# A change to a kernel

A Trainium2 kernel in raw Bass. Each change is traced through the code before it is run; then its result is given, and at the end why.

## The inputs

From the reference program:

~~~python
D_MODEL = 1024
BATCH = 1
SEQ = 256
DEPTH = 2
SSM_GROUP = 16
SSM_GROUPS = 32
SSM_WIDTH = SSM_GROUP * SSM_GROUPS
SSM_STATE = 64
N_HEADS = 8
HEAD_DIM = 64
V_DIM = 2 * HEAD_DIM
QK_WIDTH = N_HEADS * 2 * HEAD_DIM
ATTN_WIDTH = N_HEADS * V_DIM
Q_BLOCK = 128
ROPE_THETA = 10000.0
IN_COLS = SSM_WIDTH + 2 * QK_WIDTH + ATTN_WIDTH + 2 * D_MODEL
SPLITS = [SSM_WIDTH,
          SSM_WIDTH + QK_WIDTH,
          SSM_WIDTH + 2 * QK_WIDTH,
          SSM_WIDTH + 2 * QK_WIDTH + ATTN_WIDTH,
          SSM_WIDTH + 2 * QK_WIDTH + ATTN_WIDTH + D_MODEL]
D_FF = 2816
N_EXPERTS = 8
TOP_K = 2
N_DENSE = (DEPTH + 1) // 2
N_MOE = DEPTH // 2
EPS = 1e-6
SUBLN_EPS = 1e-5
kernel_name = 'hybrid_s5_diffattn_moe_trunk'
~~~

The reference program's inputs, by name, type and shape:

~~~text
x: float32 [1, 256, 1024]
positions: int32 [1, 256]
mix_norm: float32 [2, 1024]
w_in: float32 [2, 1024, 5632]
ssm_lambda_re: float32 [2, 32, 64]
ssm_lambda_im: float32 [2, 32, 64]
ssm_log_dt: float32 [2, 32]
ssm_b_re: float32 [2, 32, 64, 16]
ssm_b_im: float32 [2, 32, 64, 16]
ssm_c_re: float32 [2, 32, 16, 64]
ssm_c_im: float32 [2, 32, 16, 64]
ssm_d: float32 [2, 32, 16]
w_glu: float32 [2, 512, 512]
b_glu: float32 [2, 512]
lambda_q1: float32 [2, 64]
lambda_k1: float32 [2, 64]
lambda_q2: float32 [2, 64]
lambda_k2: float32 [2, 64]
subln: float32 [2, 128]
w_proj_ssm: float32 [2, 512, 1024]
w_proj_attn: float32 [2, 1024, 1024]
w_out: float32 [2, 1024, 1024]
ffn_norm: float32 [2, 1024]
dense_w_gate: float32 [1, 1024, 2816]
dense_w_up: float32 [1, 1024, 2816]
dense_w_down: float32 [1, 2816, 1024]
router_w: float32 [1, 1024, 8]
moe_w_gate: float32 [1, 8, 1024, 2816]
moe_w_up: float32 [1, 8, 1024, 2816]
moe_w_down: float32 [1, 8, 2816, 1024]
final_norm: float32 [1024]
~~~

## The kernel

This version passes the check below. Parts that the changes do not touch are left out, as marked.

~~~python
import math
from contextlib import ExitStack
import numpy as np
import concourse.bass as bass
from concourse import mybir
F32 = mybir.dt.float32
F32R = mybir.dt.float32r
BF16 = mybir.dt.bfloat16
I32 = mybir.dt.int32
U32 = mybir.dt.uint32
ALU = mybir.AluOpType
ACT = mybir.ActivationFunctionType
AX_X = mybir.AxisListType.X
P = 128
SEQ, D, DEPTH = 256, 1024, 2
NT = SEQ // P
KD = D // P
GROUPS, GCH, STATE = 32, 16, 64
PAIRS = GROUPS * STATE // P
SSM_W = GROUPS * GCH
CT = SSM_W // P
LAGS = 4
BLK = SEQ // LAGS
# ... lines 24 to 30 left out
DOUBLINGS = [1 << n for n in range(6)]
# ... lines 32 to 46 left out
PAIR_OF = [0, 1, 0, 1, 0, 1, 0, 0, 0, 3, 0, 3, 0, 3, 1, 0, 3, 1]
# ... lines 48 to 142 left out
def trunk(nc, t):
    ctx = ExitStack()
    with ctx:
        here = [(nc.sbuf_base + 63) // 64 * 64]
        def at(name, shape, dt, addr):
            return nc.alloc_sbuf_tensor_at(name, list(shape), dt, offset=addr)
# ... lines 149 to 153 left out
        def sb(name, shape, dt=F32):
            a = here[0]
            here[0] += size(shape, dt)
            return at(name, shape, dt, a)
# ... lines 158 to 161 left out
        def sem(name):
            return ctx.enter_context(nc.semaphore(name))
        x = sb("x_tok", [P, NT, D])
# ... lines 165 to 167 left out
        raw = sb("w_raw", [P, NRAW, SLOT])
        wh = sb("w_hi", [P, NW, SLOT], F32R)
        wl = sb("w_lo", [P, NW, SLOT], F32R)
        ident = sb("ident", [P, P])
        identb = sb("identb", [P, P], BF16)
        maskb = sb("maskb", [P, P], BF16)
        cosT = sb("rope_cos", [P, NT, 32])
        sinT = sb("rope_sin", [P, NT, 32])
        nsinT = sb("rope_nsin", [P, NT, 32])
        cols = sb("columns", [P, COLUMNS])
# ... lines 178 to 181 left out
        bglu = column("b_glu", DEPTH * CT, l=DEPTH)
        dlag = column("ssm_d", DEPTH * PAIRS, l=DEPTH)
        lre = column("lam_re", DEPTH * PAIRS, l=DEPTH)
        lim = column("lam_im", DEPTH * PAIRS, l=DEPTH)
        ldt = column("log_dt", DEPTH * PAIRS, l=DEPTH)
        nlam = sb("minus_lambda", [P, DEPTH])
        mhalf = sb("minus_half", [P, 4])
        s5m = sb("s5_mag", [P, DEPTH, PAIRS])
        s5c = sb("s5_cos", [P, DEPTH, PAIRS])
        s5s = sb("s5_sin", [P, DEPTH, PAIRS])
# ... lines 192 to 198 stand in the diff
        nb = sb("exp_bias", [P, 4])
        sm = sb("exp_sum", [P, 4])
        rs = sb("exp_rsum", [P, 4])
        c2 = sb("second_map_coef", [P, 2])
        oeps = sb("o_eps", [P, 4])
        oss = sb("o_stat", [P, 2])
        oms = sb("o_mean", [P, 2])
        ors = sb("o_rstd", [P, 2])
        lamP = sb("lambda_powers", [P, 2, LAGS + 1, DEPTH * PAIRS])
        lamC = lamP[:, :, 1:LAGS + 1, :]
        gP = sb("zoh_powers", [P, 2, LAGS, DEPTH * PAIRS])
        w4 = sb("block_turn", [P, 2, DEPTH * PAIRS])
        m4 = sb("block_mag", [P, DEPTH * PAIRS])
        delta = sb("delta16", [P, GCH])
        U4 = sb("uT_lags", [P, PAIRS, BLK])
        a_q, a_k, a_v = room(8192), room(8192), room(8192)
        a_u, a_yh, a_yl = room(4096), room(4096), room(4096)
# ... lines 216 to 223 left out
        grow = at("gain_row", [P, D], F32, a_q + 4096)
        xn = at("x_normed", [P, NT, D], F32, a_v)
        uS = at("uT_by_lag", [P, LAGS, CT, BLK], F32, a_u)
        zT = at("zT_by_lag", [P, LAGS, CT, BLK], F32, a_u)
        ySh = at("yS_hi", [P, CT, SEQ], F32R, a_yh)
        ySl = at("yS_lo", [P, CT, SEQ], F32R, a_yl)
        tab = at("s5_turns", [P, 2, PAIRS, BLK], F32, a_tab)
# ... lines 231 to 234 left out
        Dd = at("s5_d_diag", [P, PAIRS, GCH], F32, a_tab + 30720)
        gs = at("gate_ssm", [P, NT, D], F32, a_tab)
        ga = at("gate_attn", [P, NT, D], F32, a_tab + 8192)
        yBh = at("yB_hi", [P, KD, SEQ], F32R, a_tab + 16384)
        yBl = at("yB_lo", [P, KD, SEQ], F32R, a_tab + 24576)
        RI = at("s5_r", [P, 2, 4 * BLK], F32, a_rr)
        AB = at("s5_products", [P, 2, 2, 4 * BLK], F32, a_rr + 4096)
        SS = at("s5_states", [P, 2, 2, 4 * BLK], F32, a_rr + 8192)
        dec = at("s5_decay", [P, PAIRS, BLK], F32, a_rr + 12288)
        pw1 = at("setup_tmp1", [P, PAIRS, LAGS, GCH], F32, a_rr)
# ... lines 245 to 250 stand in the diff
        ropeA = at("rope_a", [P, 512], F32, a_att)
        ropeB = at("rope_b", [P, 512], F32, a_att + 2048)
        ropeC = at("rope_c", [P, 512], F32, a_att + 4096)
        prob = at("prob", [P, 2, 384], F32, a_att)
        wT = at("attn_wT", [P, 384], F32, a_att + 3072)
        osq = sb("o_square_out", [P, 256])
        osb = at("o_tok", [P, 256], F32, a_att + 4608)
        Braw = at("s5_b_raw", [P, 2, PAIRS, GCH], F32, a_att + 2048)
        act_t = at("act_ff", [P, 2 * SEQ], F32, a_q)
        sg = at("silu_g", [P, 2 * SEQ], F32, a_q + 2048)
        aTh = at("actT_hi", [P, 2, 2, SEQ], F32R, a_u)
        aTl = at("actT_lo", [P, 2, 2, SEQ], F32R, a_yh)
# ... lines 263 to 271 left out
        ysh = at("y_slots_hi", [P, D], F32R, a_yh)
        ysl = at("y_slots_lo", [P, D], F32R, a_yl)
        S = at("select", [P, NT, P], F32, a_att)
# ... lines 275 to 344 left out
        PS = ctx.enter_context(nc.psum_tensor("psum", [P, 8, 512], F32))
        def bank(b):
            return PS[:, b, :]
        s_raw = [sem(f"raw_landed{p}") for p in range(NR)]
        s_hi, s_lo, s_used = sem("w_hi_ready"), sem("w_lo_ready"), sem("w_used")
        s_x0, s_set, s_cols, s_c, s_b = sem("x_landed"), sem("rows_landed"), sem("columns_landed"), sem("c_landed"), sem("b_landed")
        s_lam = sem("lambda_rows_landed")
        s_gf, s_rw, s_out = sem("final_gain_landed"), sem("router_landed"), sem("out_stored")
        s_pool, s_dve, s_actc = sem("pool_step"), sem("dve_step"), sem("act_step")
        s_const = sem("constants_ready")
        s_q1, s_lams, s_lame = sem("decay_angle_ready"), sem("lambda_sums_ready"), sem("lambda_exp_ready")
# ... lines 356 to 362 stand in the diff
        s_acc, s_accA, s_accV = sem("acc_written"), sem("acc_taken_act"), sem("acc_taken_dve")
        s_rope = sem("roped")
        s_bu, s_buf, s_rot = sem("bu_written"), sem("bu_taken"), sem("turned_back")
        s_yc, s_yv = sem("y_products"), sem("y_taken")
        s_gsq, s_gin, s_gth, s_yg, s_ygh, s_ygl = (sem("gelu_square"), sem("gelu_inner"), sem("gelu_tanh_ready"),
                                                   sem("gelu_ready"), sem("yS_hi_ready"), sem("yS_lo_ready"))
        s_sc, s_nb, s_ex, s_w = sem("scores_written"), sem("exp_bias_ready"), sem("exp_ready"), sem("attn_w_ready")
        s_osq, s_ors, s_on = sem("o_squared"), sem("o_rstd_ready"), sem("o_normed")
        s_m = sem("m_ready")
        s_alo = sem("actT_lo_ready")
        s_gu, s_sg, s_act = sem("gate_up_written"), sem("silu_ready"), sem("act_ready")
        s_lg, s_route = sem("exp_second_ready"), sem("routed")
        s_M = sem("choices_ready")
# ... lines 376 to 381 stand in the diff
        GU0 = NJ
        USED0, USED_ROUND = 2 * USED_MIX + USED_FFN, SEG - NB
        def acc_count(l, b, q):
            if b < WO0:
                return 2 * (BLOCK_COUNT * l + b) + q + 1
            return 2 * (BLOCK_COUNT * l + WO0) + NT * q + (b - WO0) + 1
        def used(seg, i, r=None):
            if seg in (0, 2):
                blk, h, n = slot_block(i)
                if blk >= WO0 and h == n - 1:
                    return s_acc, acc_count(seg // 2, blk, NT - 1)
# ... lines 393 to 470 left out
            def do(self, ins):
                ins.then_inc(self.s, 1)
                self.n += 1
            def settle(self):
                if self.r is None:
                    self.eng.wait_ge(self.s, self.n)
                else:
                    self.eng.wait_ge(self.s, self.r * self.per + self.n)
        block = ctx.enter_context(nc.Block())
        @block.sync
        def _(sp):
# ... lines 482 to 493 left out
            def load_gain(n):
                sp.dma_start(grow[:, :], t["gain_rows"][n:n + 1, :].to_broadcast([P, D])).then_inc(s_gr, 16)
# ... lines 496 to 498 left out
            def rows(g, q):
                return slice(64 * g + GCH * q, 64 * g + GCH * (q + 1))
# ... lines 501 to 521 left out
            for seg in range(3):
                for i in range(SEG):
# ... lines 524 to 529 left out
                    if (seg, i) == (1, 5):
                        sp.wait_ge(s_xn, 8)
# ... lines 532 to 549 left out
                e = sp.value_load(eI[0:1, bass.ds(r, 1)], min_val=0, max_val=EXPERTS - 1)
                for i in range(LOADED, SEG):
                    load(3, i, round_src(i, e), r)
                e = sp.value_load(eI[0:1, bass.ds(r + 1, 1)], min_val=0, max_val=EXPERTS - 1)
                for i in range(ahead):
                    load(3, i, round_src(i, e), r, ahead=True)
            with sp.Fori(0, rounds - 1) as r:
                load_round(r, LOADED)
            load_round(rounds - 1, RAHEAD)
            o = t["out"].rearrange("(t p) d -> p t d", p=P)
            for q in range(NT):
# ... lines 561 to 569 stand in the diff
            m = m4[:, ls].rearrange("p (q o) -> p q o", o=1)
# ... lines 571 to 582 stand in the diff
            own.do(V.tensor_tensor(u, src[:, 1], wi, ALU.mult))
            own.do(V.tensor_tensor(w, src[:, 0], wi, ALU.mult))
            own.settle()
            own.do(V.tensor_tensor(T[:, 0], T[:, 0], u, ALU.subtract))
            own.do(V.tensor_tensor(T[:, 1], T[:, 1], w, ALU.add))
            own.settle()
        @block.gpsimd
        def _(pool):
            own = Own(pool, s_pool)
            own.do(nc.gpsimd.memset(ident[:, :], 0.0))
            own.do(nc.gpsimd.memset(maskb[:, :], 0.0))
            own.settle()
            own.do(nc.gpsimd.affine_select(out=ident[:, :], in_=ident[:, :], compare_op=ALU.not_equal, fill=1.0,
# ... lines 596 to 600 left out
            nc.gpsimd.tensor_copy(identb[:, :], ident[:, :]).then_inc(s_const, 1)
            def norm_power(n):
                for q in range(NT):
                    a, b = stat[:, 2 * q:2 * q + 1], stat[:, 2 * q + 1:2 * q + 2]
                    pool.wait_ge(s_ss, 4 * n + 2 * q + (1 if n else 2))
                    own.do(nc.gpsimd.tensor_scalar(mean[:, q:q + 1], a, EPS, None, ALU.add))
                    if n:
                        pool.wait_ge(s_ss, 4 * n + 2 * q + 2)
                        own.settle()
                        own.do(nc.gpsimd.tensor_tensor(mean[:, q:q + 1], mean[:, q:q + 1], b, ALU.add))
                    own.settle()
                    nc.gpsimd.tensor_tensor(rstd[:, q:q + 1], mean[:, q:q + 1], mhalf[:, 0:1], ALU.pow).then_inc(s_rstd, 1)
            norm_power(0)
            for l in range(DEPTH):
# ... lines 615 to 620 stand in the diff
                    if 0 <= s - 17 < HEADS:
                        h = s - 17
                        pool.wait_ge(s_osq, HEADS * l + h + 1)
                        own.do(nc.gpsimd.tensor_tensor(oms[:, :], oss[:, :], oeps[:, 2 * (h % 2):2 * (h % 2) + 2], ALU.add))
                        own.settle()
                        nc.gpsimd.tensor_tensor(ors[:, :], oms[:, :], mhalf[:, 0:2], ALU.pow).then_inc(s_ors, 1)
                norm_power(2 * l + 1)
            own.do(nc.gpsimd.memset(belowf[:, :], 1.0))
            own.do(nc.gpsimd.iota(iotai[:, :], pattern=[[1, P]], base=0, channel_multiplier=0))
            own.settle()
            own.do(nc.gpsimd.memset(ones[:, :], 1.0))
# ... lines 632 to 641 left out
        def _(act):
# ... lines 643 to 646 left out
            act.dma_start(grow[:, :], t["gain_rows"][0:1, :].to_broadcast([P, D])).then_inc(s_gr, 16)
            act.dma_start(rows_[:, 0:4 * DEPTH * HD], t["rows"][:, 0:4 * DEPTH * HD].to_broadcast([P, 4 * DEPTH * HD])).then_inc(s_lam, 16)
            def norm_sum(q, c, ready, dst):
                cs = slice(c * 512, (c + 1) * 512)
                act.wait_ge(*ready)
                nc.scalar.activation(dst[:, cs], x[:, q, cs], ACT.Square, scale=D ** -0.5,
                                     accum_out=stat[:, 2 * q + c:2 * q + c + 1]).then_inc(s_ss, 1)
# ... lines 654 to 656 left out
            for q in range(NT):
                nc.scalar.activation(outsq[q][:, :], x[:, q, :], ACT.Square, scale=D ** -0.5,
                                     accum_out=stat[:, 2 * q:2 * q + 1]).then_inc(s_ss, 2)
            def norm_hi(l, which, groups=range(4)):
                for g in groups:
                    n = TR_AT[l, ("h1", "h2")[which], g]
                    q, kh = g // 2, g % 2
                    act.wait_ge(s_tr, n + 1)
                    nc.scalar.activation(hTh[:, 4 * kh:4 * kh + 4, q * P:(q + 1) * P],
# ... lines 666 to 675 left out
            def setup_taken(l, w, h):
                n = TR_AT[l, w, h]
                act.wait_ge(s_tr, n + 1)
# ... lines 679 to 685 left out
            for l in range(DEPTH):
# ... lines 687 to 695 left out
                for s in range(SEG):
# ... lines 697 to 725 left out
                    if 0 <= s - 18 < HEADS:
                        h = s - 18
                        n = TR_AT[l, "oT", h]
                        act.wait_ge(s_tr, n + 1)
# ... lines 730 to 756 left out
                    if s in (6, 8, 10, 12):
                        b = (s - 4) // 2
                        dst = qT if b < 3 else kT
                        for q in range(NT):
                            n = TR_AT[l, "qkT", 2 * b + q]
                            act.wait_ge(s_tr, n + 1)
# ... lines 763 to 765 left out
                    if 0 <= s - 15 < HEADS:
                        h = s - 15
                        act.wait_ge(s_nb, HEADS * l + h + 1)
                        if h:
                            act.wait_ge(s_tr, TR_AT[l, "wT", h - 1] + 1)
# ... lines 771 to 781 left out
                    if s in (28, 30):
                        for g in (s - 28, s - 27):
                            n = TR_AT[l, "mT", g]
                            act.wait_ge(s_tr, n + 1)
# ... lines 786 to 788 left out
                for q, c in ((0, 0), (0, 1), (1, 0)):
                    norm_sum(q, c, (s_accV, ACCV_L * (l + 1) - 3 + 2 * q + c), outsq[q])
# ... lines 791 to 793 left out
                norm_sum(1, 1, (s_accV, ACCV_L * (l + 1)), outsq[1])
                norm_hi(l, 1, [2, 3])
                if l == 1:
                    act.wait_ge(s_ss, 16)
                    act.dma_start(gfin[:, :], t["final_norm"].rearrange("(o d) -> o d", o=1).to_broadcast([P, D])).then_inc(s_gf, 16)
                if l == 0:
# ... lines 800 to 817 left out
                    for q, c in ((0, 0), (0, 1), (1, 0)):
                        norm_sum(q, c, (s_xf, 2 * q + c + 1), outsq[q])
                    norm_hi(1, 0, [0])
                    norm_sum(1, 1, (s_xf, 4), outsq[1])
# ... lines 822 to 830 left out
            for g in range(2):
                n = TR_AT[1, "hs", g]
                act.wait_ge(s_tr, n + 1)
# ... lines 834 to 836 left out
            with act.Fori(0, rounds) as r:
                def written(name):
                    n = TR0 + ROUND_TR.index(name)
                    act.wait_ge(s_tr, r * R_TR + (n + 1))
# ... lines 841 to 864 left out
                    nc.scalar.activation(ysh[:, c * 512:(c + 1) * 512], bank(c), ACT.Copy).then_inc(s_ysh, 1)
            for q in range(NT):
                for c in range(2):
                    norm_sum(q, c, (s_xf, 4 + 2 * q + c + 1), outsq[2 * q])
        @block.vector
        def _(dve):
            own = Own(dve, s_dve)
            V = nc.vector
            def times_gain(n, q, c, ready=None):
                cs = slice(c * 512, (c + 1) * 512)
                if (q, c) == (0, 0):
# ... lines 876 to 886 stand in the diff
                own.do(V.tensor_copy(posf[:, :], posi[:, :]))
                own.settle()
                for q in range(NT):
                    own.do(V.tensor_scalar(ang[:, q * 32:(q + 1) * 32], invf[:, :], posf[:, q:q + 1], None, ALU.mult))
                dve.wait_ge(s_dt, 1)
                own.do(V.tensor_tensor(ang[:, NA:].rearrange("p (l q) -> p l q", l=DEPTH), lim[:, :, :], dtt[:, :, :], ALU.mult))
                V.tensor_tensor(q1[:, :, :], lre[:, :, :], dtt[:, :, :], ALU.mult).then_inc(s_q1, 1)
                own.settle()
                own.do(V.tensor_scalar(angk[:, :], ang[:, :], 1 / (2 * math.pi), ROUND, ALU.mult, ALU.add))
                own.settle()
                own.do(V.tensor_scalar(angk[:, :], angk[:, :], -ROUND, None, ALU.add))
# ... lines 898 to 917 left out
            def constants():
# ... lines 919 to 962 left out
                    own.do(V.tensor_tensor(o[0], t1, t2, ALU.subtract))
                    own.do(V.tensor_tensor(o[1], t3, t4, ALU.add))
                t1, t2, t3, t4 = (flat(a) for a in (q1, q2, q3, q4))
                lam = [(lr[:, d], li[:, d]) for d in range(LAGS + 1)]
                cmul(lam[2], lam[1], lam[1], t1, t2, t3, t4)
                cmul(lam[3], lam[2], lam[1], t1, t2, t3, t4)
                cmul(lam[4], lam[2], lam[2], t1, t2, t3, t4)
                w2 = (flat(dtt), angk[:, 0:DEPTH * PAIRS])
                c1 = (flat(s5c), flat(s5s))
                cmul(w2, c1, c1, t1, t2, t3, t4)
# ... lines 973 to 979 stand in the diff
                       .rearrange("p (d n) -> p d n", d=LAGS) for d in range(2) for a in (pw1, pw2)]
                cmul((gP[:, 0], gP[:, 1]), (lr[:, 0:LAGS], li[:, 0:LAGS]), (fr, fi), *tmp)
                own.settle()
            def b_powers(l, part):
                if part == 0:
                    dve.wait_ge(s_b, 16 * (l + 1))
                ls = slice(l * PAIRS, (l + 1) * PAIRS)
                full = [P, PAIRS, LAGS, GCH]
                br, bi = (Braw[:, c].rearrange("p q (o n) -> p q o n", o=1).to_broadcast(full) for c in range(2))
                gr, gi = (gP[:, c, :, ls].rearrange("p d (q o) -> p q d o", o=1).to_broadcast(full) for c in range(2))
# ... lines 990 to 1002 left out
            def c_powers(l, part):
                ls = slice(l * PAIRS, (l + 1) * PAIRS)
                if part == 0:
                    dve.wait_ge(s_c, 16 * (l + 1))
                    if l == 0:
                        own.do(V.tensor_reduce(delta[:, :], ident[:, :].rearrange("p (r c) -> p c r", c=GCH), AX_X, ALU.add))
# ... lines 1009 to 1036 left out
            def norm_lo(l, which, g):
                n = TR_AT[l, ("h1", "h2")[which], g]
                q, kh = g // 2, g % 2
                dve.wait_ge(s_thi, thi[0] + g + 1)
                at_ = (slice(None), slice(4 * kh, 4 * kh + 4), slice(q * P, (q + 1) * P))
                V.tensor_tensor(hTl[at_], bank(4 + n % 2).rearrange("p (k n) -> p k n", n=P), hTh[at_].bitcast(F32),
                                ALU.subtract).then_inc(s_trf[n % 2], 1)
            def rope(l, b, q):
                blk = BLOCK_COUNT * l + b
                dve.wait_ge(s_acc, 2 * blk + q + 1)
                if b > 1 and q == 0:
                    dve.wait_ge(s_tr, TR_AT[l, "qkT", 2 * (b - 1) + 1] + 1)
# ... lines 1049 to 1052 left out
                cs, sn, ns = cosT[:, q, :], sinT[:, q, :], nsinT[:, q, :]
                bc3 = lambda a: a.rearrange("p (g f) -> p g f", g=1).to_broadcast([P, 8, 32])
                own.do(V.tensor_tensor(Av[:, :, 0, :], src[:, :, 0, :], bc3(cs), ALU.mult))
                own.do(V.tensor_tensor(Av[:, :, 1, :], src[:, :, 1, :], bc3(cs), ALU.mult))
                own.do(V.tensor_tensor(Bv[:, :, 0, :], src[:, :, 1, :], bc3(ns), ALU.mult))
                V.tensor_tensor(Bv[:, :, 1, :], src[:, :, 0, :], bc3(sn), ALU.mult).then_inc(s_accV, 1)
                accv[0] += 1
                dve.wait_ge(s_accV, accv[0])
                own.settle()
                V.tensor_tensor(A[:, :], A[:, :], ropeB[:, :], ALU.add).then_inc(s_rope, 1)
                rp[0] += 1
# ... lines 1064 to 1069 stand in the diff
                bu = bank(6).rearrange("p (c n) -> p c n", c=2)
                A, B = AB[:, 0], AB[:, 1]
                own.do(V.tensor_tensor(A, bu, turn[0], ALU.mult))
                V.tensor_tensor(B, bu, turn[1], ALU.mult).then_inc(s_buf, 1)
                dve.wait_ge(s_buf, QUADS * l + b + 1)
                own.settle()
                own.do(V.tensor_tensor(RI[:, 0], A[:, 0], B[:, 1], ALU.add))
                own.do(V.tensor_tensor(RI[:, 1], A[:, 1], B[:, 0], ALU.subtract))
                own.settle()
                d = dec[:, cs, :].rearrange("p q k -> p (q k)")
                for c in range(2):
# ... lines 1081 to 1093 left out
            def out_block(l, b, tiles=range(NT)):
                pair, cs = PAIR_OF[b], slice(block_column(b), block_column(b) + 512)
                for q in tiles:
                    dve.wait_ge(s_acc, acc_count(l, b, q))
                    src = bank(2 * pair + q)
                    if b < WO0:
                        g_ = gs if b < PA0 else ga
                        i = V.scalar_tensor_tensor(g_[:, q, cs], g_[:, q, cs], 1.0, src, ALU.add, ALU.mult)
                    else:
                        i = V.tensor_tensor(x[:, q, cs], x[:, q, cs], src, ALU.add)
                    i.then_inc(s_accV, 1)
                    accv[0] += 1
            def turns(ns):
                for n in ns:
                    double_turns(own, n)
# ... lines 1109 to 1111 left out
            for q in range(NT):
                times_gain(0, q, 0)
                times_gain(0, q, 1)
                row_scale(0, q)
            dve_split(dve, 0, 0)
            for l in range(DEPTH):
# ... lines 1118 to 1126 left out
                for s in range(SEG):
                    kt = GELU_AT.get(s)
                    yb = bank(7)[:, (kt % 2) * 256:(kt % 2 + 1) * 256] if kt is not None else None
                    if 0 <= s - 17 < HEADS:
                        h = s - 17
                        n = TR_AT[l, "o", h]
                        dve.wait_ge(s_tr, n + 1)
                        if h:
                            dve.wait_ge(s_tr, TR_AT[l, "oT", h - 1] + 1)
                        V.tensor_copy(osb[:, :], bank(4 + n % 2)[:, 0:256]).then_inc(s_trf[n % 2], 1)
                    if 0 <= s - 16 < HEADS:
# ... lines 1138 to 1145 left out
                        for q in range(NT):
                            sl = slice(q * P, q * P + (q + 1) * P)
# ... lines 1148 to 1161 left out
                    if 0 <= s - 16 < HEADS:
                        h = s - 16
                        n = TR_AT[l, "wT", h]
                        dve.wait_ge(s_tr, n + 1)
                        if h:
                            dve.wait_ge(s_tr, TR_AT[l, "o", h - 1] + 1)
# ... lines 1168 to 1186 left out
                    if s == Z_LANDED_AT:
                        dve.wait_ge(s_ygh, 2 * l + 1)
                        V.scalar_tensor_tensor(by_block(ySl), by_lag(zT), 0.5, by_block(ySh).bitcast(F32),
                                               ALU.mult, ALU.subtract).then_inc(s_ygl, 1)
                    if l == 0 and s < 5:
                        split_ahead(dve_split, dve, seg, s)
                    if l == 0 and s == 0:
                        constants()
                    if l == 0 and s == 1:
                        b_powers(0, 0)
                    if l == 0 and s == 2:
# ... lines 1198 to 1208 stand in the diff
                        rope(l, (s - 2) // 2, 0)
                    if s in (5, 7, 9, 11):
                        rope(l, (s - 3) // 2, 1)
                    if s == 23:
                        dve.wait_ge(s_ygh, 2 * (l + 1))
                        V.scalar_tensor_tensor(by_block(ySl), by_lag(zT), 0.25, by_block(ySh).bitcast(F32), ALU.mult,
                                               ALU.subtract).then_inc(s_ygl, 1)
                    if s in (28, 30):
                        for g in (s - 28, s - 27):
                            n = TR_AT[l, "mT", g]
                            thi[0] += 1
# ... lines 1220 to 1224 left out
                    if s in (27, 29):
                        cs = slice(0, 512) if s == 27 else slice(512, 1024)
                        dve.wait_ge(s_accV, accv[0])
                        for q in range(NT):
                            i = V.tensor_tensor(gs[:, q, cs], gs[:, q, cs], ga[:, q, cs], ALU.add)
                        i.then_inc(s_m, 1)
                    if s < SEG - 1 and (l or s >= 5):
                        split_ahead(dve_split, dve, seg, s)
                    if s == 21:
                        dve.wait_ge(s_accA, ACCA_L * l + 2 * sum(1 for k in range(GLU + 1) if k in EVAC_BY_ACT))
                        V.scalar_tensor_tensor(by_lag(zT), by_block(glt), 1.0, by_lag(zT), ALU.add, ALU.mult).then_inc(s_yg, 1)
                def summed(q, c):
                    out_block(l, WO0 + c, [q])
                    return s_accV, accv[0]
# ... lines 1239 to 1247 stand in the diff
                row_scale(n, 1)
                for g in (2, 3):
                    norm_lo(l, 1, g)
                thi[0] += 4
                if l == 0:
                    split_ahead(dve_split, dve, seg, SEG - 1)
                    for j in range(NJ):
                        if j < NJ - 1:
                            split_ahead(dve_split, dve, 1, FFN_AT["g", j + 1] - AHEAD)
                            split_ahead(dve_split, dve, 1, FFN_AT["u", j + 1] - AHEAD)
# ... lines 1258 to 1270 left out
                        if 4 <= j < 10:
                            turns(DOUBLINGS[j - 4:j - 3])
# ... lines 1273 to 1283 left out
                        return s_xf, 2 * q + c + 1
                    for c in range(2):
                        times_gain(2, 0, c, dense_sum(0, c))
                    half = dense_sum(1, 0)
                    row_scale(2, 0)
                    times_gain(2, 1, 0, half)
                    times_gain(2, 1, 1, dense_sum(1, 1))
                    norm_lo(1, 0, 0)
                    row_scale(2, 1)
                    for g in (1, 2, 3):
                        norm_lo(1, 0, g)
# ... lines 1295 to 1302 stand in the diff
                for q in range(NT):
                    i = V.tensor_scalar(S[:, q, :], iota128[:, :], pcol[:, q:q + 1], None, ALU.is_equal)
                    if q:
                        i.then_inc(s_S, 1)
                    else:
                        own.do(i)
            n = TR_AT[1, "logitsT", 0]
            dve.wait_ge(s_tr, n + 1)
            V.tensor_copy(lgT[0:EXPERTS, :], bank(4 + n % 2)[0:EXPERTS, 0:SEQ]).then_inc(s_trf[n % 2], 1)
            n = TR_AT[1, "logits", 0]
            dve.wait_ge(s_tr, n + 1)
# ... lines 1314 to 1344 left out
            dve.wait_ge(s_tr, n + 1)
# ... lines 1346 to 1402 left out
            def scattered(r, last=False):
                for k, (q, c, b) in enumerate(SCATTERS):
# ... lines 1405 to 1407 left out
                    if last:
# ... lines 1409 to 1411 left out
                        cs = slice(c * 512, (c + 1) * 512)
                        V.tensor_tensor(outt[:, q, cs], x[:, q, cs], gfin[:, cs], ALU.mult).then_inc(s_of, 1)
# ... lines 1414 to 1416 left out
            with dve.Fori(0, rounds) as r:
# ... lines 1418 to 1429 left out
                for i in range(SEG):
                    if i == 3:
                        scattered(r)
                        for q in range(NT):
                            n = TR0 + ROUND_TR.index(f"ST{q}")
                            dve.wait_ge(s_tr, r * R_TR + (n + 1))
# ... lines 1436 to 1452 left out
                    if i in LAST_UP[:5] or i == 28:
                        j = LAST_UP.index(i) if i in LAST_UP else 5
                        n = block_width(j)
                        dve.wait_ge(s_sg, r * NB + (GU0 + j + 1))
                        if j == 5:
                            dve.wait_ge(s_tr, r * R_TR + (TR0 + ROUND_TR.index("act4") + 1))
                        V.tensor_tensor(moe_act[:, 0:n], moe_sg[:, 0:n], bank(3 + 4 * (j % 2))[:, 0:n], ALU.mult).then_inc(s_act, 1)
                for c in range(2):
                    dve.wait_ge(s_ysh, r * 2 + (c + 1))
                    V.tensor_tensor(ysl[:, c * 512:(c + 1) * 512], bank(c), ysh[:, c * 512:(c + 1) * 512].bitcast(F32),
                                    ALU.subtract).then_inc(s_ysl, 1)
            assert own.n - base == own.per
# ... lines 1465 to 1471 stand in the diff
            mm = nc.tensor.matmul
            def mm3(out, lh, ll, rh, rl, start, stop):
                mm(out, lh, rh, start=start, stop=False)
                mm(out, ll, rh, start=False, stop=False)
                return mm(out, lh, rl, start=False, stop=stop)
            def tr_bank(n):
                if n >= 2:
                    pe.wait_ge(*freed(n - 2))
                return bank(4 + n % 2)
            def tr_bank_r(r, name):
                n = TR0 + ROUND_TR.index(name)
                pe.wait_ge(*freed(n - 2, r))
                return bank(4 + n % 2)
            def transposes(dst, srcs):
                for k, s in enumerate(srcs):
                    i = nc.tensor.transpose(dst[:, k * P:(k + 1) * P], s, ident[:, :])
                i.then_inc(s_tr, 1)
            def idle_products(n, b=7):
                for _ in range(n):
                    mm(bank(b)[:, 0:P], identb[:, :], maskb[:, :], start=True, stop=True)
            def to_T(l, name, n, groups=range(4)):
                for g in groups:
# ... lines 1494 to 1504 stand in the diff
                if w == "tT":
                    pe.wait_ge(s_e, l + 1)
                halves = [slice(64 * g, 64 * g + 64) for g in range(2)]
                if w == "bT":
                    for k in range(8):
                        for r in halves:
                            i = mm(b[r, k * STATE:(k + 1) * STATE],
                                   Bl[l][r, h // 2, 8 * (h % 2) + k, :, :].rearrange("p d n -> p (d n)"), ident[r, r],
                                   start=(k == 0), stop=(k == 7))
                else:
                    for p in range(PAIRS):
                        for c, E in enumerate((Ere, Ein)):
                            for r in halves:
                                mm(b[r, p * GCH:(p + 1) * GCH], Bl[l][r, c, p, :, :].rearrange("p d n -> p (d n)"), E[r, p, 0, :],
                                   start=(p == 0 and c == 0), stop=False)
                    for r in halves:
                        i = mm(b[r, 0:PAIRS * GCH], ident[r, r], Dd[r, :, :].rearrange("p q n -> p (q n)"), start=False, stop=True)
                i.then_inc(s_tr, 1)
            def between(l, todo):
                for what, h in todo:
                    if what == "scores":
# ... lines 1526 to 1530 left out
                        for q in (1, 0):
                            for c in range(2):
                                n, off = (q + 1) * P, (1 - q) * 256
                                mm(bank(2 + c)[:, off:off + n], qT[c * 64:(c + 1) * 64, h, q * P:(q + 1) * P],
                                   kT[c * 64:(c + 1) * 64, h, 0:n], start=(q == 1), stop=False)
                        for c in range(2):
                            for q in (1, 0):
                                n, off = (q + 1) * P, (1 - q) * 256
                                i = mm(bank(2 + c)[:, off + q * P:off + n], identb[:, :], maskb[:, :],
# ... lines 1540 to 1545 left out
                    elif what == "o":
# ... lines 1547 to 1551 left out
                        mm(b[:, 0:P], wT[:, 0:P], vh[0], start=True, stop=False)
                        mm(b[:, P:2 * P], wT[:, P:2 * P], vh[0], start=False, stop=False)
                        mm(b[:, P:2 * P], wT[:, 2 * P:3 * P], vh[1], start=False, stop=True).then_inc(s_tr, 1)
# ... lines 1555 to 1566 left out
                    elif what == "bu":
# ... lines 1568 to 1573 left out
                        for k in range(4):
                            p = 4 * h + k
                            for c in range(2):
                                for g in range(2):
                                    r = slice(64 * g, 64 * g + 64)
                                    i = mm(bank(6)[r, c * 256 + k * BLK:c * 256 + (k + 1) * BLK], Bt[r, c, p, :], U4[r, p, :],
                                           start=(k == 0 and c == 0), stop=(k == 3 and c == 1))
                        i.then_inc(s_bu, 1)
                    elif what == "y":
# ... lines 1583 to 1588 left out
                        for k in range(4):
                            p = 4 * h + k
                            S = SS[:, h % 2, :, k * BLK:(k + 1) * BLK]
                            for g in range(2):
                                r = slice(64 * g, 64 * g + 64)
                                o = bank(7)[r, y0 + k * BLK:y0 + (k + 1) * BLK]
                                mm(o, Tm[r, p, :, :].rearrange("p j n -> p (j n)"), U4[r, p, :], start=(k == 0), stop=False)
                                mm(o[:, 1:BLK], Ere[r, p, 1:LAGS + 1, :].rearrange("p d n -> p (d n)"), S[r, 0, 0:BLK - 1], start=False, stop=False)
                                i = mm(o[:, 1:BLK], Ein[r, p, 1:LAGS + 1, :].rearrange("p d n -> p (d n)"), S[r, 1, 0:BLK - 1], start=False, stop=(k == 3))
# ... lines 1598 to 1609 left out
            for l in range(DEPTH):
# ... lines 1611 to 1613 left out
                else:
                    idle_products(4)
                    to_T(l, "h1", 2, [0, 1])
                    idle_products(20)
                    to_T(l, "h1", 2, [2, 3])
                    idle_products(16)
                for s in range(SEG - 2):
# ... lines 1621 to 1642 left out
                    if blk in (U_BLOCK, GLU):
                        ah, al = (hTh, hTl) if blk == U_BLOCK else (ySh, ySl)
                        for c in range(CT):
# ... lines 1646 to 1650 left out
                            for kk in range(4):
                                k = 4 * h + kk
                                cs = slice(c * P, (c + 1) * P)
                                i = mm3(o, H[:, kk, cs], L[:, kk, cs], ah[:, k, :], al[:, k, :],
# ... lines 1655 to 1659 left out
                    else:
                        ah, al = ((ySh, ySl) if blk in (PS0, PS0 + 1) else (yBh, yBl) if blk in (PA0, PA0 + 1)
                                  else (hTh, hTl))
                        for q in range(NT):
# ... lines 1664 to 1668 left out
                            for kk in range(4):
                                k = 4 * h + kk
                                tk = slice(q * P, (q + 1) * P)
# ... lines 1672 to 1678 left out
                pe.wait_ge(*freed(TR_AT[l, "mT", 3]))
                for q in range(NT):
                    for s in (SEG - 2, SEG - 1):
                        blk, h, _ = slot_block(s)
                        if (q, s) == (1, SEG - 1):
                            to_T(l, "h2", 2 * l + 1, [0, 1])
                        pe.wait_ge(s_lo, nslot(seg, s) + 1)
                        H, L = parts(seg, s, 4)
                        for kk in range(4):
                            k = 4 * h + kk
                            tk = slice(q * P, (q + 1) * P)
# ... lines 1690 to 1696 stand in the diff
                    pe.wait_ge(*freed(TR_AT[l, "h2", 3]))
                if l == 0:
                    def gate_up2(j):
                        for n, what in enumerate("gu"):
                            i_ = FFN_AT[what, j]
                            if j:
                                pe.wait_ge(s_act, j)
                            pe.wait_ge(s_lo, nslot(1, i_) + 1)
                            H, L = parts(1, i_, KD)
                            for c in range(2):
                                cs = slice(c * P, (c + 1) * P)
                                for k in range(KD):
                                    if (j, n, c, k % 4) == (0, 0, 0, 0):
                                        pe.wait_ge(*freed(TR_AT[0, "h2", 2 + k // 4]))
                                    i = mm3(bank(gate_bank(j) + n)[:, c * SEQ:(c + 1) * SEQ], H[:, k, cs], L[:, k, cs],
# ... lines 1712 to 1741 left out
            i.then_inc(s_tr, 1)
            b = tr_bank(TR_AT[1, "logits", 0])
            pe.wait_ge(*freed(TR_AT[1, "logitsT", 0]))
            for q in range(NT):
                i = nc.tensor.transpose(b[:, q * 8:(q + 1) * 8], lgT[0:EXPERTS, q * P:(q + 1) * P],
                                        ident[0:EXPERTS, 0:EXPERTS])
            i.then_inc(s_tr, 1)
            b = tr_bank(TR_AT[1, "places", 0])
            idle_products(28)
            pe.wait_ge(s_M, 1)
            mm(b[:, 0:8], below[:, :], Mb[:, 0, :], start=True, stop=False)
            mm(b[:, 8:16], onesb[:, :], Mb[:, 0, :], start=False, stop=False)
            mm(b[:, 8:16], below[:, :], Mb[:, 1, :], start=False, stop=False)
            mm(b[:, 16:24], onesb[:, :], Mb[:, 0, :], start=False, stop=False)
            mm(b[:, 16:24], onesb[:, :], Mb[:, 1, :], start=False, stop=True).then_inc(s_tr, 1)
            def gather(b, g):
                for kk in range(4):
                    k = 4 * g + kk
                    for q in range(NT):
                        i = mm(b[:, kk * P:(kk + 1) * P], xn[:, q, k * P:(k + 1) * P], S[:, q, :],
                               start=(kk == 0 and q == 0), stop=(kk == 3 and q == 1))
# ... lines 1763 to 1769 stand in the diff
            pe.wait_ge(*freed(TR_AT[1, "hs", 1]))
            pe.wait_ge(s_route, 1)
            rounds = pe.value_load(rI[0:1, 0:1], min_val=EXPERTS, max_val=MAX_ROUNDS)
            def scatter(r):
                pe.wait_ge(s_ysl, r * 2 + 2)
                for q, c, b in SCATTERS:
                    tk, cs = slice(q * P, (q + 1) * P), slice(c * 512, (c + 1) * 512)
                    mm(bank(b), ST[:, tk], ysh[:, cs], start=True, stop=False)
                    mm(bank(b), ST[:, tk], ysl[:, cs], start=False, stop=True).then_inc(s_scat, 1)
            with pe.Fori(0, rounds) as r:
# ... lines 1780 to 1836 left out
            idle_products(32, b=3)
# ... lines 1838 to 1910 left out
~~~

## The check

Each version is built for the chip and then run in the instruction-level simulator with its race detector on. The run must end, and the outputs must be finite and agree with the reference within bounds. A version can fail by a data race, a semaphore race, a deadlock, NaN or inf, wrong values, a read of memory that it has not written, or a refusal by the build. The simulator fills memory that was never written with NaN and refuses most reads of bytes that still belong to an earlier tile. The race detector takes semaphore waits and drains, with what follows from them, as order. Queue order serves between TensorE's matmuls and transposes, except in the row-tile case below; on another engine it does not order a compute instruction's write after an earlier compute instruction's read, whatever the distance. It also counts as data races, when nothing orders them, two engines on one PSUM bank and 32-partition quadrant, reads included; two matmuls from different row tiles of one tiling mode into one bank and quadrant; and two Pool instructions in which different Q7 cores both read or both write the same 16 partitions, the cores being counted from each operand's start partition. A wait on an engine's compute instruction covers its earlier compute instructions. Most reads of SBUF or PSUM bytes last written under another tensor's name are refused, padding included.

## Change 1, to the kernel above

~~~diff
--- before.py
+++ after.py
@@ -192,7 +192,6 @@
         s5fr = sb("s5_fr", [P, DEPTH, PAIRS])
         s5fi = sb("s5_fi", [P, DEPTH, PAIRS])
         stat = sb("norm_stat", [P, 4])
-        rowscale = sb("row_scale", [P, NT, P])
         mean = sb("norm_mean", [P, 4])
         rstd = sb("norm_rstd", [P, 4])
         mx = sb("score_max", [P, 4])
@@ -245,6 +244,7 @@
         pw2 = at("setup_tmp2", [P, PAIRS, LAGS, GCH], F32, a_rr + 4096)
         TS = at("s5_direct_lags", [P, PAIRS, GCH], F32, a_rr + 8192)
         Bl = [at(f"s5_b_powers{l}", [P, 2, PAIRS, LAGS, GCH], F32, (a_q, a_k)[l]) for l in range(DEPTH)]
+        ABp = at("first_turn_products", [P, 2, 2, BLK * 4], F32, a_yh)
         gel = at("gelu_tmp", [P, QUADS, 4 * BLK], F32, a_yl)
         gth = at("gelu_tanh", [P, QUADS, 4 * BLK], F32, a_yh)
         glt = at("glu_tanh", [P, CT, SEQ], F32, a_rr)
@@ -356,7 +356,7 @@
         s_ang, s_trig, s_dt = sem("angles_ready"), sem("trig_ready"), sem("dt_ready")
         s_bl, s_e, s_tmz, s_tm = sem("b_powers_ready"), sem("c_powers_ready"), sem("direct_zeroed"), sem("direct_landed")
         s_u4, s_zt = sem("u_lags_landed"), sem("z_landed")
-        s_of, s_ss, s_rstd, s_rs, s_xn, s_xs = sem("out_times_gain"), sem("norm_sum"), sem("norm_rstd_ready"), sem("row_scale_ready"), sem("x_times_gain_ready"), sem("x_normed_ready")
+        s_of, s_ss, s_rstd, s_xn = sem("out_times_gain"), sem("norm_sum"), sem("norm_rstd_ready"), sem("x_normed_ready")
         s_gr, s_xf, s_ft = sem("gain_row_landed"), sem("x_summed"), sem("dense_down_written")
         s_tr, s_thi = sem("tr_written"), sem("tr_hi_taken")
         s_trf = [sem("tr_free_even"), sem("tr_free_odd")]
@@ -376,6 +376,7 @@
         s_rwh, s_rwl = sem("router_w_hi_ready"), sem("router_w_lo_ready")
         s_S, s_ysh, s_ysl, s_scat, s_scatv = sem("select_ready"), sem("y_hi_ready"), sem("y_lo_ready"), sem("scattered"), sem("scatter_taken")
         s_fin = sem("out_ready")
+        s_w4, s_turn = sem("block_turn_ready"), sem("turns_ready")
         R_TR = len(ROUND_TR)
         TR0 = len(TR)
         USED_MIX, USED_FFN = 15, 2 * NJ - 1
@@ -561,9 +562,8 @@
                 sp.wait_ge(s_fin, q + 1)
                 sp.dma_start(o[:, q, :], outt[:, q, :]).then_inc(s_out, 16)
             sp.wait_ge(s_out, 16 * NT)
-        def start_turns(own, l):
+        def start_turns(own, l, V=nc.vector):
             ls = slice(l * PAIRS, (l + 1) * PAIRS)
-            V = nc.vector
             own.do(V.memset(tab[:, 0, :, 0:1], 1.0))
             own.do(V.memset(tab[:, 1, :, 0:1], 0.0))
             own.do(V.tensor_copy(tab[:, :, :, 1], w4[:, :, ls]))
@@ -571,12 +571,12 @@
             own.do(V.tensor_copy(dec[:, :, :], m.to_broadcast([P, PAIRS, BLK])))
             own.settle()
             own.do(V.memset(dec[:, :, 0:1], 0.0))
-        def double_turns(own, n):
-            V = nc.vector
+        def double_turns(own, n, V=nc.vector, scratch=None):
+            scratch = scratch or AB
             k = min(n, BLK - 1 - n)
             T, src = tab[:, :, :, n + 1:n + 1 + k], tab[:, :, :, 1:k + 1]
-            u = AB[:, 0].rearrange("p a n -> p (a n)")[:, 0:PAIRS * k].rearrange("p (q k) -> p q k", q=PAIRS)
-            w = AB[:, 1].rearrange("p a n -> p (a n)")[:, 0:PAIRS * k].rearrange("p (q k) -> p q k", q=PAIRS)
+            u = scratch[:, 0].rearrange("p a n -> p (a n)")[:, 0:PAIRS * k].rearrange("p (q k) -> p q k", q=PAIRS)
+            w = scratch[:, 1].rearrange("p a n -> p (a n)")[:, 0:PAIRS * k].rearrange("p (q k) -> p q k", q=PAIRS)
             wr, wi = (tab[:, c, :, n:n + 1].to_broadcast([P, PAIRS, k]) for c in range(2))
             own.do(V.tensor_tensor(T[:, 0], src[:, 0], wr, ALU.mult))
             own.do(V.tensor_tensor(T[:, 1], src[:, 1], wr, ALU.mult))
@@ -615,6 +615,13 @@
                 if l == 1:
                     pool.wait_ge(s_xn, 8)
                 nc.gpsimd.memset(Tm[:, :, :, :], 0.0).then_inc(s_tmz, 1)
+                if l == 0:
+                    pool.wait_ge(s_w4, 1)
+                    start_turns(own, 0, nc.gpsimd)
+                    own.settle()
+                    for k in DOUBLINGS:
+                        double_turns(own, k, nc.gpsimd, ABp)
+                    nc.gpsimd.memset(dec[:, :, 0:1], 0.0).then_inc(s_turn, 1)
                 if l == 1:
                     norm_power(2)
                 for s in range(SEG):
@@ -876,11 +883,13 @@
                     dve.wait_ge(s_gr, 16 * (n + 1))
                 if ready:
                     dve.wait_ge(*ready)
-                V.tensor_tensor(xn[:, q, cs], x[:, q, cs], grow[:, cs], ALU.mult).then_inc(s_xn, 1)
-            def row_scale(n, q, matrix=True):
+                own.do(V.tensor_tensor(xn[:, q, cs], x[:, q, cs], grow[:, cs], ALU.mult))
+            def row_scale(n, q):
                 dve.wait_ge(s_rstd, NT * n + q + 1)
-                if matrix:
-                    V.tensor_scalar(rowscale[:, q, :], ident[:, :], rstd[:, q:q + 1], None, ALU.mult).then_inc(s_rs, 1)
+                own.settle()
+                for c in range(2):
+                    cs = slice(c * 512, (c + 1) * 512)
+                    V.tensor_scalar(xn[:, q, cs], xn[:, q, cs], rstd[:, q:q + 1], None, ALU.mult).then_inc(s_xn, 1)
             def angles():
                 dve.wait_ge(s_set, 32)
                 NA = NT * 32
@@ -973,7 +982,7 @@
                 cmul((w4[:, 0], w4[:, 1]), w2, w2, t1, t2, t3, t4)
                 own.do(V.tensor_tensor(m4[:, :], flat(s5m), flat(s5m), ALU.mult))
                 own.settle()
-                own.do(V.tensor_tensor(m4[:, :], m4[:, :], m4[:, :], ALU.mult))
+                V.tensor_tensor(m4[:, :], m4[:, :], m4[:, :], ALU.mult).then_inc(s_w4, 1)
                 fr, fi = (flat(a).rearrange("p (o n) -> p o n", o=1).to_broadcast([P, LAGS, DEPTH * PAIRS])
                           for a in (s5fr, s5fi))
                 tmp = [a[:, 8 * d:8 * d + 8].rearrange("p q d n -> p (q d n)")[:, 0:LAGS * DEPTH * PAIRS]
@@ -1064,6 +1073,8 @@
                 dve.wait_ge(s_rope, rp[0])
             accv, rp = [0], [0]
             def states(l, b):
+                if (l, b) == (0, 0):
+                    dve.wait_ge(s_turn, 1)
                 dve.wait_ge(s_bu, QUADS * l + b + 1)
                 cs = slice(4 * b, 4 * b + 4)
                 turn = [tab[:, c, cs, :].rearrange("p (o q) k -> p o (q k)", o=1).to_broadcast([P, 2, 4 * BLK]) for c in range(2)]
@@ -1198,11 +1209,6 @@
                         b_powers(0, 1)
                     if l == 0 and s in (2, 3):
                         c_powers(0, s - 2)
-                    if l == 0 and s in (3, 4):
-                        if s == 3:
-                            start_turns(own, 0)
-                            own.settle()
-                        turns(DOUBLINGS[(0, 4)[s - 3]:(4, 6)[s - 3]])
                     if s in STATES_AT:
                         states(l, STATES_AT[s])
                     if s in (4, 6, 8, 10):
@@ -1239,9 +1245,8 @@
                 n = 2 * l + 1
                 for c in range(2):
                     times_gain(n, 0, c, summed(0, c))
-                half = summed(1, 0)
                 row_scale(n, 0)
-                times_gain(n, 1, 0, half)
+                times_gain(n, 1, 0, summed(1, 0))
                 for g in (0, 1):
                     norm_lo(l, 1, g)
                 times_gain(n, 1, 1, summed(1, 1))
@@ -1295,8 +1300,6 @@
                     thi[0] += 4
             dve.wait_ge(s_rwh, 1)
             V.tensor_tensor(rwl[:, :, :], rw[:, :, :], rwh[:, :, :].bitcast(F32), ALU.subtract).then_inc(s_rwl, 1)
-            for q in range(NT):
-                V.tensor_scalar(xn[:, q, :], xn[:, q, :], rstd[:, q:q + 1], None, ALU.mult).then_inc(s_xs, 1)
             dve_split(dve, 3, 0, PROLOGUE)
             def select():
                 own.settle()
@@ -1465,7 +1468,7 @@
             scattered(rounds, last=True)
             for q in range(NT):
                 dve.wait_ge(s_of, 2 * q + 2)
-                row_scale(4, q, matrix=False)
+                dve.wait_ge(s_rstd, NT * 4 + q + 1)
                 V.tensor_scalar(outt[:, q, :], outt[:, q, :], rstd[:, q:q + 1], None, ALU.mult).then_inc(s_fin, 1)
         @block.tensor
         def _(pe):
@@ -1494,11 +1497,7 @@
                     q, kh = g // 2, g % 2
                     b = tr_bank(TR_AT[l, name, g])
                     pe.wait_ge(s_xn, 4 * n + g + 1)
-                    pe.wait_ge(s_rs, NT * n + q + 1)
-                    for k in range(4):
-                        i = mm(b[:, k * P:(k + 1) * P], xn[:, q, (4 * kh + k) * P:(4 * kh + k + 1) * P], rowscale[:, q, :],
-                               start=(k == 0), stop=(k == 3))
-                    i.then_inc(s_tr, 1)
+                    transposes(b, [xn[:, q, k * P:(k + 1) * P] for k in range(4 * kh, 4 * kh + 4)])
             def setup(l, w, h):
                 b = tr_bank(TR_AT[l, w, h])
                 pe.wait_ge(s_bl, 2 * l + (h // 2 + 1 if w == "bT" else 2))
@@ -1690,7 +1689,7 @@
                             i = mm3(bank(2 * PAIR_OF[blk] + q), hTh[:, k, tk], hTl[:, k, tk], H[:, kk, :], L[:, kk, :],
                                     start=False, stop=(kk == 3))
                         i.then_inc(s_acc, 1)
-                idle_products(44)
+                idle_products(48, b=1)
                 to_T(l, "h2", 2 * l + 1, [2, 3])
                 idle_products(16)
                 if l:
@@ -1763,7 +1762,6 @@
                 i.then_inc(s_tr, 1)
             idle_products(12)
             pe.wait_ge(s_S, 1)
-            pe.wait_ge(s_xs, NT)
             for g in range(2):
                 gather(tr_bank(TR_AT[1, "hs", g]), g)
             idle_products(20)
~~~

### Trace

1. The diff, hunk by hunk.
- `rowscale` [P, NT, P] (1024 bytes a partition) goes; later `sb` addresses move down.
- `ABp` [P,2,2,256] F32, 4096 bytes, is placed at `a_yh`, beside `gth`, `aTl`, `ysh`, `ySh`.
- `s_rs`, `s_xs` go; `s_w4`, `s_turn` come.
- `start_turns` and `double_turns` take an engine `V`, the latter also a `scratch`.
- Pool, l == 0: waits `s_w4`, builds `tab` and `dec`, then increments `s_turn`.
- `times_gain` now counts on `s_dve`; `row_scale` scales `xn` in place and increments `s_xn` twice.
- `m4`'s last product increments `s_w4` instead of the own semaphore.
- `states(0,0)` waits `s_turn`; the Vector turns for l == 0 go.
- Order of `half`, `row_scale`, `times_gain` at n = 2l+1 changes; the `xs` scaling goes.
- The final loop waits `s_rstd` directly.
- `to_T` uses `transposes` by `ident`; `idle_products(48, b=1)`; the wait on `s_xs` goes.

2. Names and operands. `double_turns(own, n, V=nc.vector, scratch=None)` tests `scratch or AB`. With `ABp` passed the truth test is of a tensor handle; nothing printed gives it a `__len__` or `__bool__`, so it is taken as true, and `AB` is chosen for None. `AB` is defined before. Later calls `double_turns(own, n)` in `turns` still fit. `start_turns(own, 0, nc.gpsimd)` fits. All Pool operands (`tab`, `w4`, `m4`, `dec`, `ABp`) are SBUF, legal for Pool; memset, tensor_copy and tensor_tensor are used on Pool elsewhere.

3. Does the double loop fit its scratch? k = min(n, 63-n) gives 1, 2, 4, 8, 16, 31. PAIRS = 32*64/128 = 16. For n = 32, 16*31 = 496 floats against 2*256 = 512 in `scratch[:, 0]`. `ABp` has shape [P,2,2,256], so `[:, 0]` is [P,2,256]. Fits.

4. Pool ordering inside the sequence. In `start_turns` the memsets and copies write distinct places: `tab[:,0,:,0:1]`, `tab[:,1,:,0:1]`, `tab[:,:,:,1]`, all of `dec`. Then `own.settle()`, then `own.do(V.memset(dec[:, :, 0:1], 0.0))` after it. The caller does `own.settle()`. In `double_turns` the four products go to T[:,0], T[:,1], u, w; then settle, subtract and add, settle. The next trip reads after that. So Pool's own reads follow waits.
The end memset `nc.gpsimd.memset(dec[:, :, 0:1], 0.0).then_inc(s_turn, 1)` rewrites zeros already written and waited for. A wait on `s_turn` covers earlier Pool instructions. Full 128-partition operands put each core on its own partitions, so no cross-core clash arises.

5. Does Pool read settled inputs? `w4` is written by `cmul` with `own.do`, and `m4` by `V.tensor_tensor(m4...).then_inc(s_w4, 1)` after `own.settle()`. The settle between covers `w4` and the first `m4`. So at `s_w4` >= 1 both are complete. `m4` is no longer counted on `s_dve`: who on Vector reads `m4` later? `start_turns(own, 1)` on Vector, far later, with `m` from `m4`. That `m4` write has no own count, yet later own settles wait for later Vector instructions, and a wait on an engine's compute instruction covers its earlier compute instructions. Closed by the `own.settle()` after the `gP` `cmul`.

6. Own counts. `assert own.n - base == own.per` concerns the dynamic loop only. The base grows or shrinks with added `do` calls; whether `Own` carries a fixed offset is set by `own.n`, and lines near 1414 are left out. On Pool, `own.n` grows too; its settle compares with `self.n`. Consistent.

7. Is `tab` or `dec` memory free when Pool writes it? `tab` is at `a_tab`, 2*16*64*4 = 8192 bytes; `dec` is at `a_rr + 12288`, 4096 bytes. Before, Vector wrote them at s == 3, after `constants()`, `b_powers(0,*)` at s == 1, 2 and `c_powers(0,0)`, with `c_powers(0,1)` at s == 3. Now Pool starts inside `constants()`, while Vector goes on. Which of those use overlapping bytes? `pw1` is at `a_rr` with 16*4*16*4 = 4096 bytes, `pw2` at `a_rr+4096`, `TS` at `a_rr+8192` with 16*16*4 = 1024. None reaches `a_rr+12288`. `tmp` lies in `pw1` and `pw2`. `Dd` is at `a_tab+30720`. Lines 231 to 234 hide other tensors at `a_tab` (the likes of `Ere`, `Ein`, `Bt`, `Tm`), but `Tm`, `Ere` are used together with `tab` during the `bu` and `y` phases, so they cannot share its 8192 bytes. `q1`..`q4`, `dtt`, `ang`, `angk` lie in the unprinted lines; whether they share `dec` or `tab` is unseen.

8. Is `ABp` at `a_yh` free? It holds 4096 bytes there. Users under that address: `ySh` (first written at `s_ygh`, after gelu), `gth` (gelu tanh, after y products), `aTl` (seg 1), `ysh`. `gth` of l = 0 is written by Scalar after Vector and the states of l = 0, which follow `s_turn`: states(0,0) waits for it, then `SS` feeds y, y feeds the gelu. So the overwriting of `ABp` follows Pool's last use through `s_turn`. Setup tensors at `a_yh` in unprinted lines (216 to 223) cannot be checked. A partial clue: `Bl` sits at `a_q`, `a_k`, each 2*16*4*16*4 = 8192 bytes, `xn` at `a_v`, `grow` at `a_q+4096`.

9. `grow` at `a_q + 4096` overlaps `Bl[0]` at `a_q`. Vector writes `Bl[0]` in `b_powers(0,..)` after `times_gain(0,..)` read `grow`. `times_gain` now counts by `own.do`, and `row_scale` settles each q. The last `times_gain(0,1,1)` is settled in `row_scale(0,1)`. On Vector a later write after an earlier read needs a wait, and that settle gives it. Closed.

10. `s_xn` counts. Per norm, each `row_scale` adds 2, two q's give 4, as the four `times_gain` gave before. `to_T` waits `4 * n + g + 1` with g = 2q + c: g 0 needs 1 (q 0, c 0 scaled), g 1 needs 2, and so on. Norm 0 gives 4, norm 1 gives 8, norm 2 gives 12, norm 3 gives 16. Other waits: `sp.wait_ge(s_xn, 8)` at (1,5) and `pool.wait_ge(s_xn, 8)` for l == 1: 8 now arrives after the scaling of norm 1, which comes after all `times_gain(1,...)` reads of `grow`. Good. In the initial loop q 0 is gain, gain, scale, then q 1; no `x` issue.

11. Does the scaled write wait on its own earlier write? `own.settle()` sits before the two `tensor_scalar` instructions in `row_scale`, after `dve.wait_ge(s_rstd, ...)`. For n = 2: `times_gain(2,0,0)`, `(2,0,1)`, `half = dense_sum(1,0)`, `row_scale(2,0)`, `times_gain(2,1,0)`, `(2,1,1)`, `norm_lo(1,0,0)`, `row_scale(2,1)`. Order kept. But does PE's h1 transposition of g = 0 wait for more than is met before `norm_lo(1,0,0)`? `norm_lo` needs `s_thi`, from Scalar `norm_hi(1,0,[0])`, which needs `s_tr` from `to_T(l,"h1",2,[0,1])`, which needs `s_xn` >= 9 and 10. Those come from `row_scale(2,0)`, before it. In Scalar: `norm_sum` (0,0),(0,1),(1,0) on `s_xf`, then `norm_hi(1,0,[0])`, then `norm_sum(1,1)` on `s_xf` 4. `row_scale(2,0)` needs `s_rstd` >= 5, from Pool after stat sums of q 0: met. `dense_sum(1,1)` gives `s_xf` 4 before `norm_lo`. Then `row_scale(2,1)` needs `s_rstd` 6, after `norm_sum(1,1)`, after `norm_hi(1,0,[0])`, which needs PE's g 0 only. No cycle.

12. n = 1 and 3: `times_gain(n,0,0,summed)`, `(n,0,1)`, `row_scale(n,0)`, then `times_gain(n,1,0,summed(1,0))`, `norm_lo` g 0, 1, `times_gain(n,1,1,summed(1,1))`, `row_scale(n,1)`. `row_scale(n,0)` needs `s_rstd`, which Pool gives from `s_ss` 4n+1 and 4n+2. Scalar gives those from `norm_sum(0,0)`, `(0,1)` waiting on `s_accV` at `ACCV_L*(l+1) - 3` and `-2`. Those come from `summed(0,0)` and `summed(0,1)`, earlier on Vector. Scalar's third `norm_sum(1,0)` waits `ACCV_L*(l+1)-1`, which `summed(1,0)` gives after `row_scale(n,0)`; what follows in Scalar (lines 791 to 793, presumably `norm_hi` 0, 1) comes after it. `norm_lo` g 0 comes after `summed(1,0)` on Vector. No cycle here.
On PE, (q, s) == (1, SEG-1) runs `to_T(l,"h2",..,[0,1])` before the last products of q 1. `summed(1,0)` needs `s_acc` for b = WO0, q 1; with `acc_count` = base + 2q + (b-WO0) + 1 = base+3. That is issued at (1, SEG-2), before `to_T`. `to_T` needs `s_xn` of `row_scale(n,0)`, which needs `summed(0,0/1)` at base+1, base+2. Fine. `summed(1,1)` at base+4 follows `to_T` and Vector's `norm_lo` follows `s_thi` from Scalar. No cycle.

13. Pool blocking: can Pool's wait on `s_w4` stall something needed before it? Before it Pool does `norm_power(0)` and the `Tm` memset. `constants()` runs at Vector s == 0, after `row_scale(0,..)` and `split_ahead`. It needs `s_trig`, `s_lame`, from Scalar; Pool work after the wait includes the `s` loop for o-norms and `norm_power(2l+1)`. `s_const` and `s_tmz` come before. What does `c_powers(0,·)` or `setup` need of Pool? Only `ident`, which Pool writes before the wait. No cycle.

14. `states(0,0)` waits `s_turn`, so Vector reads of `tab` and `dec` come after Pool's writes. For l = 1 Vector rewrites `tab` in seg 1 by `start_turns(own, 1)`; Pool's accesses ended long before. PE or others reading `tab` bytes: `gs` at `a_tab` follows states on Vector. Ordered through `s_turn`.

15. The transposes. `transposes(b, [xn[:, q, k*P:(k+1)*P] ...])` gives four `nc.tensor.transpose(dst, s, ident)` in F32, into a bank of 512 floats; `i.then_inc(s_tr, 1)` is inside. An fp32 transpose into F32 PSUM matches PSUM dtype. Each transpose clears bits, nothing accumulates, and the Trainium skill's PSUM page allows four 128x128 transposes in one bank. `ident` is written by Pool: does PE wait for it? `s_xn` follows a Vector `row_scale` that previously read `ident` through `rowscale`; now `row_scale` reads no `ident`. The order now needed: PE's first `to_T` wait of `s_xn` comes from Vector, which waited `s_rstd`, from Pool's `norm_power(0)`, issued after `ident`'s `affine_select`. Pool's `own.settle()` in `norm_power(0)` comes after the `own.do` on `ident`, and `rstd`'s increment comes after. A chain exists: `ident` -> Pool settle -> `s_rstd` -> Vector -> `s_xn` -> PE. Closed even without `s_const`.

16. Other readers of `ident` on Vector: `delta` in `c_powers`, at s >= 2, after `row_scale(0,..)` waited `s_rstd`. Closed likewise.

17. The `gather` reads `xn` and `S`. The scaling of `xn` for n = 3 is in `row_scale(3,q)`, ordered to PE by `s_xn` >= 16 in `to_T(1,"h2",3,..)`. So the missing `s_xs` is covered, and `xn` is scaled once: `xn` * rstd, as the old `s_xs` step did. Values match.

18. Rewrites of `xn` at the next norm. `times_gain(n+1, 0, 0)` writes `xn` while PE transposes read it. For n = 1 over n = 0: Vector has waited much PE progress (`s_acc`, `s_tr`). For n = 2 over 1 equally, through `norm_lo`. Within n, `times_gain(n,1,..)` writes q 1, PE reads q 0. Closed. `xn` at `a_v` is also `a_v` for v data; those are as before, except that the scaling write must precede v's write; v needs h1, hence `s_xn`.

19. The final loop: `dve.wait_ge(s_of, 2*q+2)`, `dve.wait_ge(s_rstd, NT*4+q+1)`. Removing `own.settle` there matches the old function with `matrix=False`, which only waited `s_rstd`. Closed.

20. `idle_products(48, b=1)` writes bank 1, columns 0 to 127, on all partitions. Before it was bank 7. Who uses bank 1 at that time? The o-output blocks WO0, WO0+1 go to `bank(2 * PAIR_OF[blk] + q)`. `PAIR_OF` ends `..., 0, 3, 1`, 18 entries, so with WO0 = 16 the pairs are 3 and 1: banks 6, 7 and 2, 3. Block 15 has pair 0: banks 0, 1. So bank 7 holds WO0's q = 1 result, and `idle_products` on bank 7 after the last products would collide with Vector's `summed(1,0)` read of bank 7; with the new order `summed(1,0)` comes after `row_scale`, but `to_T` [0,1] comes earlier on PE. The move to bank 1 avoids that. Is bank 1 free? Its last data is block 15's (pair 0, q 1), read by Vector `out_block` for PA0+1 perhaps, before `s_m` and the mT transposes that PE waited for. The next products there come later on PE. Each idle product is start/stop, and PE queue order serves. Bank 1 passes.

21. The remaining question is the memory `ABp` on first touch. Pool writes u and w fully before reading them. `gth` later is written by Scalar before it is read, under its own name. `ySh` at `a_yh` is written in full by its own instruction. Closed as far as printed.

22. Semaphore limits: two removed, two added (`s_rs`, `s_xs` against `s_w4`, `s_turn`). SBUF falls by 1024 bytes. The moved addresses: `rowscale` is 1024 bytes, a multiple of 64, so alignment is kept.

23. Residual `AB` race: Vector's `c_powers` at s 2, 3 may use tensors at `a_rr`; Pool uses `ABp` at `a_yh`, not `AB`. `Braw` is at `a_att+2048`, away from it. The scratch was moved precisely out of `pw1` and `pw2`.

24. Weighing. No fault is shown. The riskiest new access is Pool's write of `tab`, `dec` and `ABp` while Vector still runs `constants`, `b_powers` and `c_powers`; readers are closed by `dve.wait_ge(s_turn, 1)`, and the overlaps of `tab`, `dec` and `a_yh` with the setup temporaries in the unprinted lines are the residue of doubt. The forecast is that the version passes.

Verdict before the run: it passes the check (chance of passing: 70 in 100).

### Result

The version passed the check. It also gave the right result on a Trainium2 chip.

## Why change 1 passed

A near version failed with a data race:

~~~text
PsumBankConflict: PSUM bank conflict (core 0): PE WRITE(psum) and the earlier DVE READ(psum) both use PSUM bank 7, partitions 0-31, and nothing orders them: the earlier instruction is DVE instruction #362 and engine PE is only synchronized with DVE instructions through #361.
Prior Instruction I-3266 : DVE TensorTensor wait:S[acc_written]>=35 out=[dt.float32@x_tok_49_set+1024:[[2048, 128], [1, 512]]] in=[dt.float32@x_tok_49_set+1024:[[2048, 128], [1, 512]], dt.float32@psum_set+3584:[[4096, 128], [1, 512]]] op=AluOpType.add  update:S[acc_taken_dve]++1
[cut]
~~~

From that version to this one:

~~~diff
--- before.py
+++ after.py
@@ -1690,5 +1690,5 @@
                                     start=False, stop=(kk == 3))
                         i.then_inc(s_acc, 1)
-                idle_products(48)
+                idle_products(48, b=1)
                 to_T(l, "h2", 2 * l + 1, [2, 3])
                 idle_products(16)
~~~

The easiest break is PSUM bank 7 after the output products. `acc_count` with q = 1 and block WO0 = 16 gives 32 + 2 + 0 + 1 = 35, and `PAIR_OF[16]` is 3, so the result lies in bank 2·3 + 1 = 7. The near version's message names this read: a Vector add after `acc_written` >= 35, at `psum_set+3584` = 7·512.

The change puts `times_gain(n, 1, 0, summed(1, 0))` after `row_scale(n, 0)`. The transposes of groups 0 and 1 wait for `s_xn` from that `row_scale` and, in `tr_bank`, for earlier tiles to be taken, so TensorE is ordered behind instruction #361 (likely the second scaling) but not behind read #362. `idle_products(48)`, whose default is `b=7`, then writes bank 7.

In the kernel before, `half = summed(1, 0)` stood ahead of `row_scale`, and `to_T` waited on `s_rs`, so the read was covered.

`idle_products(48, b=1)` writes a bank whose last printed owner is block 15. Its read likely precedes `s_m`, behind `dve.wait_ge(s_accV, accv[0])`, and so the mT transposes TensorE waited for. The rule, two engines on one bank and quadrant, is in the message, the check and the Trainium skill's PSUM page.

The Pool-built turns are held by `dve.wait_ge(s_turn, 1)`.

The trace in hindsight. Step 20 decided it: it found bank 7, the read moved behind `row_scale`, and why bank 1 serves; the near run confirms the bank 7 half.

Step 23 is false in "moved precisely out of pw1 and pw2": `AB` spans `a_rr+4096` to `a_rr+8192`, which is `pw2` alone; `pw1` ends where it begins. Step 7 is false in "Before, Vector wrote them at s == 3" for `tab`: the last two doublings ran at s == 4.

Steps 7, 8 and 14 rested on left-out lines for overlaps and for the second layer's start; step 2 guessed the handle's truth value; step 20 guessed block 15's reader. The pass settles these doubts for the check, and the stated chip result shows right output there.

To carry over. When a scale step that releases TensorE is moved ahead of a Vector read of PSUM, check which later filler products write that bank, since TensorE's wait then no longer covers the read.
